# A change to a kernel

A Trainium2 kernel in raw Bass. Each change is traced through the code before it is run; then its result is given, and at the end why.

## The inputs

From the reference program:

~~~python
D_MODEL = 1024
BATCH = 1
SEQ = 1024
DEPTH = 2
CHUNK = 64
N_META = 16
N_A_LAYERS = DEPTH // 2
N_B_LAYERS = DEPTH - N_A_LAYERS
GDN_HEADS = 8
GDN_HEAD_DIM = 128
GDN_WIDTH = GDN_HEADS * GDN_HEAD_DIM
CONV_WIDTH = 4
SB_HEADS = 16
SB_HEAD_DIM = 64
SB_WIDTH = SB_HEADS * SB_HEAD_DIM
SB_BLOCK = 128
D_FF = -(-(8 * D_MODEL) // (3 * 256)) * 256
GDN_IN_COLS = 4 * GDN_WIDTH + 2 * GDN_HEADS
EPS = 1e-6
kernel_name = "yoco_gdn_stickbreaking_hybrid"
_drawn_inputs = setup_inputs
def setup_inputs(seed: int = 0) -> dict:
    key = jax.random.key(seed)
    ks = jax.random.split(key, 20)
    f32 = jnp.float32
    dense = lambda k, shape, fan_in: jax.random.normal(k, shape, f32) * (fan_in ** -0.5)
    gain = lambda k, shape: 1.0 + 0.02 * jax.random.normal(k, shape, f32)
    dt = jnp.exp(jax.random.uniform(ks[5], (N_A_LAYERS, GDN_HEADS), f32, math.log(1e-3), math.log(1e-1)))
    return {
        "x": jax.random.normal(ks[0], (BATCH, SEQ, D_MODEL), f32),
        "meta_tokens": jax.random.normal(ks[1], (N_META, D_MODEL), f32),
        "gdn_norm_g": gain(ks[2], (N_A_LAYERS, D_MODEL)),
        "gdn_w_in": dense(ks[3], (N_A_LAYERS, D_MODEL, GDN_IN_COLS), D_MODEL),
        "gdn_conv_w": dense(ks[4], (N_A_LAYERS, CONV_WIDTH, 3 * GDN_WIDTH), CONV_WIDTH),
        "gdn_a_log": jnp.log(jax.random.uniform(ks[6], (N_A_LAYERS, GDN_HEADS), f32, 1.0, 16.0)),
        "gdn_dt_bias": dt + jnp.log(-jnp.expm1(-dt)),
        "gdn_onorm_g": gain(ks[7], (N_A_LAYERS, GDN_HEAD_DIM)),
        "gdn_w_out": dense(ks[8], (N_A_LAYERS, GDN_WIDTH, D_MODEL), GDN_WIDTH),
        "kv_norm_g": gain(ks[9], (D_MODEL,)),
        "w_kv": dense(ks[10], (D_MODEL, 2 * SB_WIDTH), D_MODEL),
        "sb_norm_g": gain(ks[11], (N_B_LAYERS, D_MODEL)),
        "sb_w_q": dense(ks[12], (N_B_LAYERS, D_MODEL, SB_WIDTH), D_MODEL),
        "sb_w_o": dense(ks[13], (N_B_LAYERS, SB_WIDTH, D_MODEL), SB_WIDTH),
        "ffn_norm_g": gain(ks[14], (DEPTH, D_MODEL)),
        "ffn_w_gate_up": dense(ks[15], (DEPTH, D_MODEL, 2 * D_FF), D_MODEL),
        "ffn_w_down": dense(ks[16], (DEPTH, D_FF, D_MODEL), D_FF),
        "final_norm_g": gain(ks[17], (D_MODEL,)),
    }
def setup_inputs(seed=0):
    import zlib
    import numpy as np
    out = dict(_drawn_inputs(seed))
    spreads = {}
    factors = {'gdn_onorm_g': 4.438,
     'kv_norm_g': 5.395,
     'sb_norm_g': 8.0,
     'ffn_norm_g': 3.021,
     'final_norm_g': 2.872}
    for name, (base, spread) in spreads.items():
        noise = np.random.default_rng([zlib.crc32(name.encode()), seed]).standard_normal(out[name].shape)
        drawn = base * np.exp(spread * noise) if base else spread * noise
        out[name] = __import__('jax').numpy.asarray(drawn.astype(out[name].dtype))
    for name, factor in factors.items():
        out[name] = (out[name] * factor).astype(out[name].dtype)
    return out
~~~

## The kernel

This version passes the check below. Parts that the changes do not touch are left out, as marked.

~~~python
import concourse.bass as bass
from concourse import mybir
from contextlib import ExitStack
F32 = mybir.dt.float32
F32R = mybir.dt.float32r
BF16 = mybir.dt.bfloat16
ALU = mybir.AluOpType
ACT = mybir.ActivationFunctionType
D = 1024
KT = D // 128
SEQ = 1024
META = 16
L = SEQ + META
# ... lines 14 to 17 left out
NC = L // C
# ... lines 19 to 23 left out
QB = SEQ // 128
PAIRS = 8
ALL_CH = [(0, 348), (348, 346), (694, 346)]
SEQ_CH = [(META, 512), (META + 512, 512)]
SEQ_NCH = [(META + 256 * i, 256) for i in range(4)]
# ... lines 29 to 49 left out
    rest = C - full * 2 * b
    return ([(0, full, 2 * b)] if full else []) + ([(full * 2 * b, 1, rest)] if rest else [])
CONSTS = 5 + sum(3 if w > 1 << v else 1 for v in range(LEVELS) for _, _, w in level_blocks(1 << v))
def pair_groups():
    gs = [("V", 0, 0, 4, "act"), ("V", 0, 4, 4, "act"), ("V", 0, 8, 1, "act")]
    for u in range(2 * QB):
        i = u % QB
        gs.append(("W", u, 0, min(4, i + 1), "act"))
# ... lines 58 to 64 stand in the diff
def copied(n, engine):
    return sum(g[4] == engine for g in GROUPS[:n])
Z0 = (3 * 512, 0)
def group_numbers(kind, u=0):
    return [n for n, g in enumerate(GROUPS) if g[0] == kind and g[1] == u]
def down_banks(nch):
    return list(range(2 * nch, 8)) + list(range(nch, 2 * nch))
def trunk(nc, x, meta_tokens, gdn_norm_g, gdn_w_in, gdn_conv_w, gdn_a_log, gdn_dt_bias, gdn_onorm_g,
          gdn_w_out, kv_norm_g, w_kv, sb_norm_g, sb_w_q, sb_w_o, ffn_norm_g, ffn_w_gate_up,
          ffn_w_down, final_norm_g, out):
    ds = bass.ds
    s_in = nc.dram_tensor("s_in", (NC, 128, 32 * C), F32).ap()
    s_kv = nc.dram_tensor("s_kv", (16, 128, L), F32).ap()
    s_q = nc.dram_tensor("s_q", (8, 128, SEQ), F32).ap()
# ... lines 79 to 87 left out
    with ctx:
        def sem(name):
            return ctx.enter_context(nc.semaphore(name))
        def keep(name, shape, dt=F32):
            return ctx.enter_context(nc.sbuf_tensor(name, shape, dt))
        hT = keep("hT", [128, KT, L])
        XH = keep("XH", [128, KT, L], F32R)
        XL = keep("XL", [128, KT, L], F32R)
# ... lines 96 to 110 left out
        with ExitStack() as a:
# ... lines 112 to 120 left out
            with ExitStack() as b:
                cin = b.enter_context(nc.sbuf_tensor("cin", [128, L + 3], F32))
                cac = b.enter_context(nc.sbuf_tensor("cac", [128, L], F32))
                obuf = b.enter_context(nc.sbuf_tensor("obuf", [128, 2, L], F32))
            with ExitStack() as b:
                gact = b.enter_context(nc.sbuf_tensor("gact", [128, L], F32))
                aact = b.enter_context(nc.sbuf_tensor("aact", [128, L], F32))
                AH = b.enter_context(nc.sbuf_tensor("AH", [128, 2, L], F32R))
                AL = b.enter_context(nc.sbuf_tensor("AL", [128, 2, L], F32R))
# ... lines 130 to 133 left out
        with ExitStack() as a:
# ... lines 135 to 142 left out
            B = [{n: core(f"{n}{g}", s) for n, s in [
# ... lines 144 to 146 left out
                ("X", [C, GW]), ("V", [C, 512]), ("K", [C, 512]), ("Kd", [C, 512]),
                ("Ke", [C, 512]), ("u", [C, 512]), ("S", [128, 512]),
                ("o", [128, GW]), ("kdx", [C, HG])]} for g in range(2)]
            for b in B:
                b["tg"], b["WT"], b["on"] = b["X"], b["dec"], b["Qd"]
        with ExitStack() as a:
            def att(name, shape, dt=F32):
                return a.enter_context(nc.sbuf_tensor(name, shape, dt))
            kraw = [att(f"kraw{i}", [128, L]) for i in range(2)]
            qraw = [att(f"qraw{i}", [128, SEQ]) for i in range(2)]
            KH = [att(f"KH{i}", [128, L], F32R) for i in range(2)]
            KL = [att(f"KL{i}", [128, L], F32R) for i in range(2)]
            QS = [att(f"QS{i}", [128, SEQ], F32R) for i in range(2)]
            vT = att("vT", [128, L])
            Vt = att("Vt", [128, 9, 128])
            kp = [att(f"kp{i}", [128, L]) for i in range(2)]
            sg = [att(f"sg{i}", [128, L]) for i in range(2)]
            Pr = [att(f"Pr{i}", [128, L + 1]) for i in range(2)]
# ... lines 165 to 171 stand in the diff
        raw_in = [sem(f"raw_in{s}") for s in range(6)]
        w_hi = sem("w_hi")
        w_lo = sem("w_lo")
        mm_chunk = sem("mm_chunk")
        taken = sem("taken")
        d_mm = sem("d_mm")
        d_add = sem("d_add")
        sq_r, ss_r, r_r, xn_r, xh_r, xl_r = (sem(n) for n in (
            "sq_r", "ss_r", "r_r", "xn_r", "xh_r", "xl_r"))
        ssln, cin0, c_dt = sem("ssln"), sem("cin0"), sem("c_dt")
        x_in, p_in, cst, cst2, x_tr, x_cpa, x_cpv, p_tr, p_cp = (sem(n) for n in (
            "x_in", "p_in", "cst", "cst2", "x_tr", "x_cpa", "x_cpv", "p_tr", "p_cp"))
        ab_in, ab_h, ab_l, ab_mm, ab_cp, sml = (sem(n) for n in (
            "ab_in", "ab_h", "ab_l", "ab_mm", "ab_cp", "sml"))
        conv = sem("conv")
        ob = sem("ob")
        stored = [sem("stored0"), sem("stored1")]
        silu_g, act_a, act_h, act_l = (sem(n) for n in ("silu_g", "act_a", "act_h", "act_l"))
        o_tr, o_cpa, o_cpv, o_out = sem("o_tr"), sem("o_cpa"), sem("o_cpv"), [sem("o_out0"), sem("o_out1")]
# ... lines 191 to 194 left out
            NORMS[name] = (chs, n0, col)
            n0 += len(chs)
        XL0 = {n: NORMS[n][1] for n in NORMS}
        def xn_needed(norm, ph, ch):
            return XL0[norm] + (ch + 1) * (len(NORMS[norm][0]) // ph.nch)
        cs = {}
        for n in ("sq tg ss gb rn eg kn dm qd dmm dec kk tr att nt0 kt kde nt lt u1 t1p t1 x xc tu u "
                  "wt wtc up us op sp sm2 snew oc osq oss orn on1 on2 oh ol").split():
# ... lines 203 to 210 stand in the diff
            w = {P_GO: w_go, P_KV: w_kvv, P_Q: w_q, P_O: w_o}[ph]
            return w[:, :, ds(j * 128, 128)]
        def slot3(t):
            return t[:, :].rearrange("p (k n) -> p k n", k=KT)
        def ffn_jobs(layer, g, last=False):
            gu, dn = w_gu[layer], w_dn[layer]
            col = g * 256
            return [gu[:, :, ds(FF + col, 128)], gu[:, :, ds(col + 128, 128)],
                    gu[:, :, ds(FF + col + 128, 128)],
                    None if last else gu[:, :, ds(col + 256, 128)], (dn, g * 2), (dn, g * 2 + 1)]
        @block.sync
        def _(sp):
# ... lines 223 to 228 left out
            sp.dma_start(xin[0:META, 8, :], meta_tokens).then_inc(x_in, 16)
# ... lines 230 to 236 left out
            with sp.Fori(0, GH - 1) as h:
                for s in range(4):
                    sp.wait_ge(w_lo, h * 4 + s + 1)
                    sp.dma_start(slot3(raw[s]), w_in[:, :, ds(h * 128 + s * D + 128, 128)]).then_inc(raw_in[s], 16)
# ... lines 241 to 245 left out
            with sp.Fori(0, NC) as c:
                for g in range(2):
                    sp.wait_ge(cs["kn"][g], c)
                    sp.wait_ge(cs["sq"][g], c)
                    sp.wait_ge(cs["tr"][g], c)
                sp.dma_start(Xc[:, :, :], s_in[ds(c, 1), :, 0:24 * C].rearrange("a p (t j) -> p (a t) j", j=C)).then_inc(c_load, 16)
                for g in range(2):
                    sp.wait_ge(cs["on2"][g], c)
                sp.dma_start(Gt[:, :, :], s_in[ds(c, 1), :, 24 * C:32 * C].rearrange("a p (t j) -> p (a t) j", j=C)).then_inc(c_gate, 16)
            for g in range(2):
                sp.wait_ge(cs["ol"][g], NC)
# ... lines 257 to 264 left out
            def ffn(ph, layer):
                sp.wait_ge(w_lo, ph.job0)
                sp.dma_start(slot3(raw[0]), w_gu[layer][:, :, 0:128]).then_inc(raw_in[0], 16)
                def group(g, first, last):
                    for i, src in enumerate(ffn_jobs(layer, g, last)):
                        if src is None:
                            continue
                        s = (1 + i - (last and i > 3)) % 6
                        if not (first and s):
                            sp.wait_ge(w_lo, g * 6 + (ph.job0 + 1 + i - (last and i > 3) - 5))
                        dst = raw[s]
                        if isinstance(src, tuple):
                            sp.dma_start(dst[:, :], src[0][ds(src[1], 1)].rearrange("a p n -> p (a n)")).then_inc(raw_in[s], 16)
                        else:
                            sp.dma_start(slot3(dst), src).then_inc(raw_in[s], 16)
                group(0, True, False)
                with sp.Fori(1, FG - 1) as g:
                    group(g, False, False)
                group(FG - 1, False, True)
# ... lines 284 to 290 left out
            def load_head(j, b):
                for half in range(2):
                    rows = slice(64 * half, 64 * half + 64)
                    sp.dma_start(kraw[b][rows, :], s_kv[ds(j, 1), 64 * b:64 * b + 64].rearrange("a p n -> p (a n)")).then_inc(t_load[b], 16)
                    sp.dma_start(qraw[b][rows, :], s_q[ds(j, 1), 64 * b:64 * b + 64].rearrange("a p n -> p (a n)")).then_inc(t_load[b], 16)
            def load_v(j):
                sp.dma_start(vT[:, :], s_kv[ds(j + 8, 1)].rearrange("a p n -> p (a n)")).then_inc(t_vload, 16)
            load_head(0, 0)
            load_v(0)
            load_head(0, 1)
            with sp.Fori(0, PAIRS - 1) as i:
                sp.wait_ge(t_lo, i * 4 + 2)
                load_head(i + 1, 0)
                sp.wait_ge(t_tr, i * NGR + 3)
# ... lines 305 to 311 stand in the diff
                sp.wait_ge(o_cpa, t + 1)
                sp.wait_ge(o_cpv, t + 1)
                sp.dma_start(out[0, t * 128:(t + 1) * 128, :], fo[:, t % 2, :]).then_inc(o_out[t % 2], 16)
            for b in range(2):
                sp.wait_ge(o_out[b], 16 * QB // 2)
            for b in range(2):
                sp.wait_ge(stored[b], 16 * 28)
        @block.gpsimd
        def _(pool):
# ... lines 321 to 359 left out
            with pool.Fori(0, GH) as h:
# ... lines 361 to 370 left out
            with pool.Fori(0, NC) as c:
# ... lines 372 to 377 left out
                pool.tensor_copy(cur[:, :], sm[:, ds(c, 1), :].rearrange("p a n -> p (a n)")).then_inc(c_cur, 1)
                pool.wait_ge(c_load, c * 16 + 16)
                pool.wait_ge(c_cur, c + 1)
                for g in range(2):
# ... lines 382 to 385 left out
                    pool.tensor_tensor(b["sq"][:, :, :].rearrange("p w (h j) -> p w h j", h=HG), src, src,
                                       ALU.mult).then_inc(cs["sq"][g], 1)
                    pool.wait_ge(cs["gb"][g], c)
                    pool.tensor_tensor(b["tg"][:, :].rearrange("p (h j) -> p h j", h=HG),
                                       tri[:, :].unsqueeze(1).broadcast_to([C, HG, C]),
                                       cur[:, 32 + HG * g:32 + HG * g + HG].unsqueeze(2).broadcast_to([C, HG, C]),
                                       ALU.mult).then_inc(cs["tg"][g], 1)
# ... lines 393 to 398 left out
                for g in range(2):
# ... lines 400 to 402 left out
                    pool.tensor_tensor(nt3, nt3, cur[:, 8 + HG * g:8 + HG * g + HG].unsqueeze(2).broadcast_to([C, HG, C]),
                                       ALU.mult).then_inc(cs["nt"][g], 1)
                for v in range(LEVELS):
                    for g in range(2):
# ... lines 407 to 415 left out
                        pool.tensor_tensor(b["LT"][:, v % LTB, :].rearrange("p (h j) -> p h j", h=HG),
                                           b["NT"][:, :].rearrange("p (h j) -> p h j", h=HG),
                                           lvl[:, v, :].unsqueeze(1).broadcast_to([C, HG, C]),
                                           ALU.mult).then_inc(cs["lt"][g], 1)
                        if v == 2:
# ... lines 421 to 423 left out
                            pool.tensor_tensor(b["Kd"][:, :].rearrange("p (h d) -> p h d", h=HG), k3,
                                               b["kdx"][:, :].unsqueeze(2).broadcast_to([C, HG, 128]),
                                               ALU.mult).then_inc(cs["kde"][g], 1)
                            pool.tensor_tensor(b["Ke"][:, :].rearrange("p (h d) -> p h d", h=HG), k3,
                                               cur[:, 24 + HG * g:24 + HG * g + HG].unsqueeze(2).broadcast_to([C, HG, 128]),
                                               ALU.mult).then_inc(cs["kde"][g], 1)
                for g in range(2):
# ... lines 431 to 434 left out
                    pool.tensor_tensor(s3, s3, egl.broadcast_to([128, HG, 128]), ALU.mult).then_inc(cs["sm2"][g], 1)
                for g in range(2):
                    b = B[g]
                    pool.wait_ge(cs["oc"][g], c + 1)
                    pool.tensor_tensor(b["sq"][:, 0, :], b["o"][:, :], b["o"][:, :], ALU.mult).then_inc(cs["osq"][g], 1)
            for g in range(2):
                pool.wait_ge(cs["ol"][g], NC)
            with pool.Fori(0, 4) as i:
                for s in range(4):
                    pool.wait_ge(taken, i * 12 + (TAKEN0[P_KV] + 3 * (s + 1)))
                    pool.dma_start(s_kv[ds(i * 4 + s, 1)].rearrange("a p n -> p (a n)"), obuf[:, s % 2, :]).then_inc(stored[s % 2], 16)
            with pool.Fori(0, 2) as i:
                for s in range(4):
                    pool.wait_ge(taken, i * 8 + (TAKEN0[P_Q] + 2 * (s + 1)))
                    pool.dma_start(s_q[ds(i * 4 + s, 1)].rearrange("a p n -> p (a n)"), obuf[:, s % 2, 0:SEQ]).then_inc(stored[s % 2], 16)
            for b in range(2):
                pool.wait_ge(stored[b], 16 * 28)
# ... lines 452 to 479 stand in the diff
                act.wait_ge(raw_in[s], count)
                act.activation(WH[s][:, :], raw[s][:, :], ACT.Copy).then_inc(w_hi, 1)
            def norm(name, h_ready):
                chs, n0, _ = NORMS[name]
                for j, (t0, n) in enumerate(chs):
                    h_ready(act, j)
                    act.wait_ge(ss_r, n0 + j)
# ... lines 487 to 491 left out
                    act.activation(r, PS[:, j, 0:n], ACT.Ln, bias=epsc[:, 0:1], scale=1.0 / D).then_inc(ssln, 1)
                    act.wait_ge(ssln, n0 + j + 1)
                    act.activation(r, r, ACT.Exp, scale=-0.5).then_inc(r_r, 1)
                    act.wait_ge(xn_r, n0 + j + 1)
                    if name != "fin":
                        act.activation(XH[:, :, t0:t0 + n], xnb[:, :, 0:n], ACT.Copy).then_inc(xh_r, 1)
            for t in range(9):
                n = META if t == 8 else 128
                t0 = 0 if t == 8 else META + 128 * t
                act.wait_ge(x_tr, 2 * t + 1)
                act.activation(hT[:, 0:4, t0:t0 + n],
                               PS[:, 2 * (t % 3), :].rearrange("p (k n) -> p k n", k=4)[:, :, 0:n], ACT.Copy).then_inc(x_cpa, 1)
# ... lines 504 to 506 left out
            act.activation(wabH[:, :, :], wab[:, :, :], ACT.Copy).then_inc(ab_h, 1)
            for s in range(4):
                hi(s, 16)
            act.wait_ge(xl_r, 3)
            def in_job(h, s, last):
                b = s % 2
                for ch, (t0, n) in enumerate(ALL_CH):
                    act.wait_ge(mm_chunk, h * 12 + (3 * s + ch + 1))
                    src = PS[:, 3 * b + ch, 0:n]
                    if s < 3:
                        act.activation(cin[:, 3 + t0:3 + t0 + n], src, ACT.Copy).then_inc(taken, 1)
# ... lines 518 to 521 left out
                if not last:
                    hi(s, h * 16 + 32)
# ... lines 524 to 527 left out
            with act.Fori(0, GH - 1) as h:
# ... lines 529 to 534 left out
            act.activation(t80[1][:, :, :], t80[1][:, :, :], ACT.Exp, scale=-1.0).then_inc(sml, 1)
            act.activation(t80[2][:, :, :], ab[:, :, 8:16], ACT.Exp, scale=-1.0).then_inc(sml, 1)
# ... lines 537 to 540 left out
            act.activation(sm[:, :, 0:8], PS[0:C, 7, 0:8 * NC].rearrange("p (c h) -> p c h", h=8), ACT.Copy).then_inc(sml, 1)
            act.wait_ge(sml, 14)
            act.activation(t80[3][:, :, :], sm[:, :, 0:8], ACT.Exp).then_inc(sml, 1)
            with act.Fori(0, NC) as c:
                for g in range(2):
# ... lines 546 to 550 left out
                    act.activation(b["rr"][:, :, :], b["rr"][:, :, :], ACT.Exp, scale=-0.5).then_inc(cs["rn"][g], 1)
# ... lines 552 to 559 left out
                for g in range(2):
                    b = B[g]
                    act.wait_ge(cs["tr"][g], c + 1)
                    act.activation(b["K"][:, :], PS[0:C, 4 * g + 2, :], ACT.Copy)
                    act.activation(b["V"][:, :], PS[0:C, 4 * g + 3, :], ACT.Copy).then_inc(cs["kt"][g], 1)
                for v in range(LEVELS - 1):
                    for g in range(2):
                        b = B[g]
                        act.wait_ge(cs["x"][g], c * (LEVELS - 1) + v + 1)
                        act.activation(b["X"][:, :], PS[0:C, 4 * g + 1, 0:GW], ACT.Copy).then_inc(cs["xc"][g], 1)
                for g in range(2):
                    b = B[g]
                    act.wait_ge(cs["wt"][g], c + 1)
                    act.activation(b["WT"][:, :], PS[:, 4 * g, 0:GW], ACT.Copy).then_inc(cs["wtc"][g], 1)
                for g in range(2):
                    b = B[g]
                    act.wait_ge(cs["op"][g], c + 1)
                    act.activation(b["o"][:, :], PS[:, 4 * g + 2, 0:GW], ACT.Copy).then_inc(cs["oc"][g], 1)
                for g in range(2):
                    b = B[g]
                    act.wait_ge(cs["oss"][g], c + 1)
                    act.activation(b["rr"][:, 0, :], PS[:, 4 * g, 0:GW], ACT.Ln, bias=epsc[:, 0:1], scale=1.0 / GD).then_inc(cs["orn"][g], 1)
                    act.wait_ge(cs["orn"][g], c * 2 + 1)
                    act.activation(b["rr"][:, 0, :], b["rr"][:, 0, :], ACT.Exp, scale=-0.5).then_inc(cs["orn"][g], 1)
                for g in range(2):
                    b = B[g]
                    act.wait_ge(cs["on2"][g], c + 1)
                    act.activation(XH[:, HG * g:HG * g + HG, ds(c * C, C)],
                                   b["on"][:, :].rearrange("p (h j) -> p h j", h=HG), ACT.Copy).then_inc(cs["oh"][g], 1)
            for g in range(2):
                act.wait_ge(cs["ol"][g], NC)
# ... lines 591 to 598 left out
            def ffn(ph, layer, name, h_ready):
                nch, chs = ph.nch, ph.chunks
                t00 = chs[0][0]
                W = chs[-1][0] + chs[-1][1] - t00
# ... lines 603 to 605 left out
                def activate(g, t):
# ... lines 607 to 613 left out
                    act.activation(AH[:, t, 0:W], aact[:, 0:W], ACT.Copy).then_inc(act_h, 1)
                def body(g, nxt):
                    activate(g, 0)
                    activate(g, 1)
                    if nxt:
                        for s in (1, 2, 3, 4):
                            act.wait_ge(mm_chunk, g * (4 * nch) + (ph.mm0 + nch * (s + 1)))
                            hi(s, g * 16 + 16 * (ph.slot0[s] + 2))
                        act.wait_ge(d_mm, g * DU + (d0 + DU))
                        hi(5, g * 16 + 16 * (ph.slot0[5] + 2))
                    if nxt == 1:
                        hi(0, g * 16 + 16 * (ph.slot0[0] + 3))
                act.wait_ge(mm_chunk, ph.mm0)
                hi(0, 16 * (ph.slot0[0] + 1))
                norm(name, h_ready)
                for s in range(1, 6):
                    hi(s, 16 * (ph.slot0[s] + 1))
                act.wait_ge(mm_chunk, ph.mm0 + nch)
                hi(0, 16 * (ph.slot0[0] + 2))
                act.wait_ge(xl_r, XL0[name] + len(NORMS[name][0]))
                with act.Fori(0, FG - 2) as g:
# ... lines 635 to 641 left out
            def project(ph, name, tiles0):
                act.wait_ge(xl_r, XL0[name] + len(NORMS[name][0]))
                for l in range(ph.jobs):
                    b = l % 2
                    act.wait_ge(stored[b], 16 * ((tiles0 + l) // 2))
                    for ch, (t0, n) in enumerate(ph.chunks):
                        o0 = t0 - ph.chunks[0][0]
                        act.wait_ge(mm_chunk, ph.mm0 + ph.nch * l + ch + 1)
                        act.activation(obuf[:, b, o0:o0 + n], PS[:, ph.nch * b + ch, 0:n], ACT.Copy).then_inc(taken, 1)
                    next_split(ph, l)
            first_splits(P_KV)
            act.wait_ge(d_mm, 24 * FG)
            norm("kv", lambda e, j: e.wait_ge(d_add, 24 * (FG - 1) + 8 * (j + 1)))
            project(P_KV, "kv", 32)
            first_splits(P_Q)
            for b in range(2):
                act.wait_ge(stored[b], 16 * 24)
# ... lines 659 to 681 stand in the diff
                dst = Vt if kind == "V" else wT[u % 2]
                act.activation(dst[0:rows, k0:k0 + nb, :], src[0:rows], ACT.Copy).then_inc(t_ca, 1)
            def split_head(j, b):
                act.wait_ge(t_load[b], j * 64 + 64)
                act.activation(KH[b][:, :], kraw[b][:, :], ACT.Copy).then_inc(t_hi, 1)
                act.activation(QS[b][:, :], qraw[b][:, :], ACT.Copy).then_inc(t_hi, 1)
            def pair(j, last):
# ... lines 689 to 699 stand in the diff
                        split_head(j + 1, 0)
                if not last:
                    split_head(j + 1, 1)
                head_out(j, 1)
                for n in group_numbers("O"):
                    copy_group(j, n)
            def head_out(j, b):
                free(act, t_pv, j * 16 + (8 * b + 8))
                act.activation(ot[:, :, 64 * b:64 * b + 64], PS[:, 7, :].rearrange("p (i d) -> p i d", d=64), ACT.Copy).then_inc(t_o, 1)
# ... lines 709 to 719 stand in the diff
            ffn(P_F1, 1, "f1", lambda e, j: e.wait_ge(taken, TAKEN0[P_O] + P_O.mm))
            act.wait_ge(d_mm, 24 * FG + 16 * FG)
            norm("fin", lambda e, j: e.wait_ge(d_add, 24 * FG + 16 * (FG - 1) + 8 * (j // 2 + 1)))
            for t in range(QB):
                act.wait_ge(o_tr, 2 * t + 1)
                if t >= 2:
                    act.wait_ge(o_out[t % 2], 16 * (t // 2))
                act.activation(fo[:, t % 2, 0:512], PS[:, 4 + 2 * (t % 2), :], ACT.Copy).then_inc(o_cpa, 1)
        @block.vector
        def _(dve):
            own = {"n": 0}
            def norm(name):
                chs, n0, col = NORMS[name]
                for j, (t0, n) in enumerate(chs):
# ... lines 734 to 737 left out
                    if name == "fin":
                        for m in range(KT):
                            dst = hT[:, m, t0:t0 + n]
                            x_ = dve.scalar_tensor_tensor(dst, hT[:, m, t0:t0 + n], pvec[:, col + m:col + m + 1],
                                                          rs[:, (n0 + j) % 2, 0:n], ALU.mult, ALU.mult)
                        x_.then_inc(xn_r, 1)
                        continue
                    for m in range(KT):
                        x_ = dve.scalar_tensor_tensor(xnb[:, m, 0:n], hT[:, m, t0:t0 + n], pvec[:, col + m:col + m + 1],
                                                      rs[:, (n0 + j) % 2, 0:n], ALU.mult, ALU.mult)
# ... lines 748 to 750 left out
                    dve.tensor_tensor(XL[:, :, t0:t0 + n], xnb[:, :, 0:n], XH[:, :, t0:t0 + n].bitcast(F32),
                                      ALU.subtract).then_inc(xl_r, 1)
            def lo(s, count):
                dve.wait_ge(w_hi, count)
                dve.tensor_tensor(WL[s][:, :], raw[s][:, :], WH[s][:, :].bitcast(F32), ALU.subtract).then_inc(w_lo, 1)
            for t in range(9):
                n = META if t == 8 else 128
                t0 = 0 if t == 8 else META + 128 * t
# ... lines 759 to 767 left out
            dve.tensor_tensor(wabL[:, :, :], wab[:, :, :], wabH[:, :, :].bitcast(F32), ALU.subtract).then_inc(ab_l, 1)
# ... lines 769 to 800 left out
            dve.scalar_tensor_tensor(t80[1][:, :, :], t80[0][:, :, :], -1.0, t80[0][:, :, :], ALU.mult, ALU.max).then_inc(sml, 1)
# ... lines 802 to 807 left out
            dve.scalar_tensor_tensor(sm[:, :, 32:40], t80[0][:, :, :], -1.0, alog[:, :].unsqueeze(1).broadcast_to([C, NC, 8]),
                                     ALU.mult, ALU.mult).then_inc(sml, 1)
            dve.reciprocal(sm[:, :, 16:24], t80[2][:, :, :]).then_inc(sml, 1)
            dve.wait_ge(sml, 11)
            dve.tensor_scalar(sm[:, :, 8:16], sm[:, :, 16:24], -1.0, None, ALU.mult).then_inc(sml, 1)
            dve.wait_ge(sml, 15)
            dve.tensor_scalar(sm[:, :, 24:32], t80[3][:, :, :], -1.0, None, ALU.mult).then_inc(sml, 1)
            with dve.Fori(0, NC) as c:
                dve.wait_ge(c_cur, c + 1)
                dve.wait_ge(c_load, c * 16 + 16)
                for g in range(2):
# ... lines 819 to 827 left out
                    dve.tensor_tensor(b["kdx"][:, :].unsqueeze(2), gb[:, :, C - 1:C], gj, ALU.subtract).then_inc(cs["dm"][g], 1)
                    dve.wait_ge(cs["rn"][g], c * 2 + 2)
                    dve.tensor_tensor(b["KQ"][:, 0, :], k3, b["rr"][:, 1, :], ALU.mult)
                    dve.scalar_tensor_tensor(b["KQ"][:, 1, :], q3, GD ** -0.5, b["rr"][:, 0, :], ALU.mult, ALU.mult).then_inc(cs["kn"][g], 1)
                    dve.wait_ge(cs["kn"][g], c + 1)
                    dve.wait_ge(cs["eg"][g], c + 1)
                    dve.tensor_tensor(b["Qd"][:, :], b["KQ"][:, 1, :], b["EG"][:, :], ALU.mult).then_inc(cs["qd"][g], 1)
                for g in range(2):
# ... lines 836 to 839 left out
                    dve.tensor_tensor(b["NT"][:, :], PS[0:C, 4 * g, 0:GW], b["dec"][0:C, :], ALU.mult).then_inc(cs["nt0"][g], 1)
                    dve.tensor_tensor(b["attn"][:, :], PS[0:C, 4 * g + 1, 0:GW], b["dec"][0:C, :], ALU.mult).then_inc(cs["att"][g], 1)
# ... lines 842 to 860 left out
                for g in range(2):
                    b = B[g]
                    dve.wait_ge(cs["up"][g], c + 1)
                    dve.tensor_tensor(b["u"][:, :].rearrange("p (h d) -> p h d", h=HG),
                                      PS[0:C, 4 * g + 1, :].rearrange("p (h d) -> p h d", h=HG),
                                      cur[:, 16 + HG * g:16 + HG * g + HG].unsqueeze(2).broadcast_to([C, HG, 128]),
                                      ALU.mult).then_inc(cs["us"][g], 1)
# ... lines 868 to 871 left out
                    dve.tensor_tensor(b["S"][:, :], PS[:, 4 * g + 3, :], b["S"][:, :], ALU.add).then_inc(cs["snew"][g], 1)
                dve.wait_ge(c_gate, c * 16 + 16)
                for g in range(2):
# ... lines 875 to 877 left out
                    dve.tensor_tensor(b["on"][:, :], b["o"][:, :], b["rr"][:, 0, :], ALU.mult).then_inc(cs["on1"][g], 1)
                    dve.wait_ge(cs["on1"][g], c + 1)
                    dve.scalar_tensor_tensor(b["on"][:, :], b["on"][:, :], pvec[:, ON:ON + 1],
                                             Gt[:, HG * g:HG * g + HG, :].rearrange("p h j -> p (h j)"),
                                             ALU.mult, ALU.mult).then_inc(cs["on2"][g], 1)
                for g in range(2):
                    b = B[g]
                    dve.wait_ge(cs["on2"][g], c + 1)
                    dve.wait_ge(cs["oh"][g], c + 1)
                    dst = slice(HG * g, HG * g + HG)
                    dve.tensor_tensor(XL[:, dst, ds(c * C, C)], v3(b["on"][:, :]),
                                      XH[:, dst, ds(c * C, C)].bitcast(F32), ALU.subtract).then_inc(cs["ol"][g], 1)
# ... lines 890 to 899 left out
            def ffn(ph, layer):
                nch, chs = ph.nch, ph.chunks
                t00 = chs[0][0]
                W = chs[-1][0] + chs[-1][1] - t00
# ... lines 904 to 911 left out
                lo(0, ph.job0 + 7)
                def tile(g, t):
                    for ch, (t0, n) in enumerate(chs):
# ... lines 915 to 920 left out
                        dve.tensor_tensor(aact[:, o], PS[:, nch + ch, 0:n], gact[:, o], ALU.mult).then_inc(act_a, 1)
                    dve.wait_ge(act_h, g * 2 + (t + 1 + 2 * FG * layer))
                    dve.wait_ge(act_a, g * (2 * nch) + (a0 + nch * (t + 1)))
                    dve.tensor_tensor(AL[:, t, 0:W], aact[:, 0:W], AH[:, t, 0:W].bitcast(F32), ALU.subtract).then_inc(act_l, 1)
                def body(g, nxt):
# ... lines 926 to 928 left out
                    if nxt:
                        for k, s in enumerate((1, 2, 3, 4)):
                            lo(s, g * 6 + (j + k + 1))
# ... lines 932 to 939 left out
                    if nxt:
                        lo(5, g * 6 + (j + 5))
                    if nxt == 1:
                        lo(0, g * 6 + (j + 6))
                with dve.Fori(0, FG - 2) as g:
# ... lines 945 to 947 left out
            for g in range(2):
                dve.wait_ge(cs["ol"][g], NC)
            add_phase(P_GO)
            ffn(P_F0, 0)
            for s in range(4):
                lo(s, P_KV.job0 + s + 1)
            norm("kv")
            for l in range(P_KV.jobs - 4):
                lo(l % 4, P_KV.job0 + l + 5)
            for s in range(4):
                lo(s, P_Q.job0 + s + 1)
            norm("sb")
            for l in range(P_Q.jobs - 4):
# ... lines 961 to 967 stand in the diff
                    if engine != "dve":
                        continue
                    rows = META if k0 == 8 else 128
                    dve.wait_ge(t_tr, j * NGR + (n + 1))
# ... lines 972 to 992 stand in the diff
            for t in range(QB):
                dve.wait_ge(o_tr, 2 * t + 2)
                if t >= 2:
                    dve.wait_ge(o_out[t % 2], 16 * (t // 2))
                dve.tensor_copy(fo[:, t % 2, 512:1024], PS[:, 5 + 2 * (t % 2), :]).then_inc(o_cpv, 1)
        @block.tensor
        def _(pe):
            def norm(name):
                chs, n0, _ = NORMS[name]
                for j, (t0, n) in enumerate(chs):
# ... lines 1003 to 1006 left out
            def chunk(s, bank, t0, n):
                for k in range(KT):
                    wh, wl = WH[s][:, 128 * k:128 * k + 128], WL[s][:, 128 * k:128 * k + 128]
                    xh, xl = XH[:, k, t0:t0 + n], XL[:, k, t0:t0 + n]
                    pe.matmul(PS[:, bank, 0:n], wl, xh, start=(k == 0), stop=False)
                    pe.matmul(PS[:, bank, 0:n], wh, xl, start=False, stop=False)
                    m = pe.matmul(PS[:, bank, 0:n], wh, xh, start=False, stop=(k == KT - 1))
# ... lines 1014 to 1016 left out
            for t in range(9):
                n = META if t == 8 else 128
# ... lines 1019 to 1036 left out
            for c in range(NC):
                for k in range(KT):
                    xh, xl = XH[:, k, c * C:(c + 1) * C], XL[:, k, c * C:(c + 1) * C]
# ... lines 1040 to 1059 left out
            with pe.Fori(0, NC) as c:
# ... lines 1061 to 1070 left out
                for g in range(2):
# ... lines 1072 to 1085 left out
                    m.then_inc(cs["tr"][g], 1)
# ... lines 1087 to 1093 left out
                for v in range(LEVELS - 1):
                    for g in range(2):
                        b, p0 = B[g], 4 * g
                        if v == 0:
                            pe.wait_ge(cs["t1"][g], c + 1)
                            pe.wait_ge(cs["u1"][g], c + 1)
                            pe.wait_ge(cs["att"][g], c + 1)
# ... lines 1101 to 1117 left out
                for g in range(2):
# ... lines 1119 to 1123 left out
                    m.then_inc(cs["wt"][g], 1)
# ... lines 1125 to 1149 left out
            for g in range(2):
                pe.wait_ge(cs["ol"][g], NC)
# ... lines 1152 to 1162 left out
            def ffn(ph, layer, name):
# ... lines 1164 to 1188 left out
                def body(g, last):
                    j = ph.job0 + 1
                    for k, (s, bank0) in enumerate(((1, nch), (2, 0), (3, nch), (4, 0))):
                        if k == 3 and last:
# ... lines 1193 to 1202 left out
                        for ch, (t0, n) in enumerate(chs):
                            chunk(s, bank0 + ch, t0, n)
                    if last:
# ... lines 1206 to 1210 left out
                with pe.Fori(0, FG - 1) as g:
# ... lines 1212 to 1220 left out
            PSf = PS[:, :, :].rearrange("p b n -> p (b n)")
            pe.wait_ge(taken, TAKEN0[P_O])
            def scores(j, u):
                h, i, b = u // QB % 2, u % QB, u % 2
                n, q = META + 128 * (i + 1), QS[h][:, 128 * i:128 * i + 128]
                if i == 0:
                    pe.wait_ge(t_lo, j * 4 + (2 * (u // QB) + 2))
                if u >= 2:
                    pe.wait_ge(t_sg, j * 16 + (u - 1))
                for c0 in range(0, n, 512):
                    c1 = min(c0 + 512, n)
                    m0 = max(c0, n - 128)
                    z = PSf[:, Z0[b] + c0:Z0[b] + c1]
                    pe.matmul(z, q, KL[h][:, c0:c1], start=True, stop=False)
                    m = pe.matmul(z, q, KH[h][:, c0:c1], start=False, stop=m0 >= c1)
                    if m0 < c1:
                        m = pe.matmul(PSf[:, Z0[b] + m0:Z0[b] + c1], identb[:, :], maskb[:, m0 - n + 128:c1 - n + 128],
                                      start=False, stop=True)
                m.then_inc(t_z, 1)
# ... lines 1240 to 1250 stand in the diff
                    if kind == "O":
                        rn = 128
                    m = pe.transpose(PS[0:rn, 5 + n % 2, 128 * (k - k0):128 * (k - k0) + 128], src, ident[:, :])
                m.then_inc(t_tr, 1)
            def weigh(j, u):
                i, h = u % QB, u // QB
                gs = group_numbers("W", u)
                for n in gs:
                    _, _, k0, nb, engine = GROUPS[n]
# ... lines 1260 to 1266 stand in the diff
                        rn = META if k == 8 else 128
                        m = pe.matmul(PS[:, 7, 64 * i:64 * i + 64], wT[u % 2][0:rn, k, :], Vt[0:rn, k, 64 * h:64 * h + 64],
                                      start=(k == 0), stop=(n == gs[-1]))
                m.then_inc(t_pv, 1)
            def pair(j, last):
                pe.wait_ge(t_vload, j * 16 + 16)
# ... lines 1273 to 1284 stand in the diff
                weigh(j, 2 * QB - 1)
                pe.wait_ge(t_o, j * 2 + 2)
                for n in group_numbers("O"):
                    group(j, n)
            pe.sem_inc(t_pv, 1)
            scores(0, 0)
            scores(0, 1)
# ... lines 1292 to 1298 stand in the diff
            norm("fin")
            for t in range(QB):
                if t == 0:
                    pe.wait_ge(d_add, 24 * FG + 16 * FG)
                pe.wait_ge(xn_r, XL0["fin"] + t // 2 + 1)
                if t >= 2:
                    pe.wait_ge(o_cpa, t - 1)
                    pe.wait_ge(o_cpv, t - 1)
                for half in range(2):
                    for k in range(4):
                        m = pe.transpose(PS[:, 4 + 2 * (t % 2) + half, 128 * k:128 * k + 128],
                                         hT[:, 4 * half + k, META + 128 * t:META + 128 * t + 128], ident[:, :])
# ... lines 1311 to 1314 left out
def kernel(**inputs):
# ... lines 1316 to 1325 left out
    out = nc.dram_tensor("out_0", (1, SEQ, D), _mybir.dt.float32, kind="ExternalOutput").ap()
# ... lines 1327 to 1329 left out
~~~

## The check

Each version is built for the chip and then run in the instruction-level simulator with its race detector on. The run must end, and the outputs must be finite and agree with the reference within bounds. A version can fail by a data race, a semaphore race, a deadlock, NaN or inf, wrong values, a read of memory that it has not written, or a refusal by the build. The simulator fills memory that was never written with NaN and refuses most reads of bytes that still belong to an earlier tile.

## Change 1, to the kernel above

~~~diff
--- before.py
+++ after.py
@@ -58,7 +58,7 @@
         if i > 3:
             gs.append(("W", u, 4, i - 3, "dve"))
         gs.append(("W", u, 8, 1, "dve"))
-    return gs + [("O", 0, 0, 3, "act"), ("O", 0, 3, 3, "act"), ("O", 0, 6, 2, "act")]
+    return gs + [("O", 0, 0, 3, "dve"), ("O", 0, 3, 3, "dve"), ("O", 0, 6, 2, "dve")]
 GROUPS = pair_groups()
 NGR = len(GROUPS)
 assert NGR % 2 == 0
@@ -165,7 +165,6 @@
             wt = [att(f"wt{i}", [128, L]) for i in range(2)]
             wT = [att(f"wT{i}", [128, 9, 128]) for i in range(2)]
             ot = att("ot", [128, QB, 128])
-            oT = att("oT", [128, SEQ])
         with ExitStack() as a:
             fo = a.enter_context(nc.sbuf_tensor("fo", [128, 2, D], F32))
         PS = ctx.enter_context(nc.psum_tensor("PS", [128, 8, 512], F32))
@@ -203,8 +202,8 @@
             cs[n] = [sem(f"c_{n}{g}") for g in range(2)]
         c_load, c_gate, c_cur, c_s0 = sem("c_load"), sem("c_gate"), sem("c_cur"), sem("c_s0")
         t_load = [sem("t_load0"), sem("t_load1")]
-        (t_vload, t_hi, t_lo, t_z, t_kp, t_sg, t_p, t_w, t_tr, t_ca, t_cd, t_pv, t_o, t_oh, t_ol, t_one) = (
-            sem(f"t_{n}") for n in "vload hi lo z kp sg p w tr ca cd pv o oh ol one".split())
+        (t_vload, t_hi, t_lo, t_z, t_kp, t_sg, t_p, t_w, t_tr, t_ca, t_cd, t_pv, t_o, t_oh, t_one) = (
+            sem(f"t_{n}") for n in "vload hi lo z kp sg p w tr ca cd pv o oh one".split())
         def free(eng, s, n):
             eng.wait_ge(s, n + 1)
         def weights_of(ph, j, layer=0):
@@ -305,7 +304,7 @@
                 load_v(i + 1)
                 sp.wait_ge(t_lo, i * 4 + 4)
                 load_head(i + 1, 1)
-            free(sp, t_ol, PAIRS)
+            free(sp, t_cd, PAIRS * copied(NGR, "dve"))
             plain(P_O)
             ffn(P_F1, 1)
             for t in range(QB):
@@ -452,28 +451,14 @@
             pool.wait_ge(mm_chunk, P_O.mm0)
             for b in range(2):
                 pool.memset(Pr[b][:, L:L + 1], 1.0).then_inc(t_one, 1)
-            def split_head(j, b):
-                pool.wait_ge(t_hi, j * 4 + (2 * b + 2))
-                pool.tensor_tensor(KL[b][:, :], kraw[b][:, :], KH[b][:, :].bitcast(F32), ALU.subtract).then_inc(t_lo, 1)
-                pool.wait_ge(t_lo, j * 4 + (2 * b + 1))
-                pool.tensor_tensor(QS[b][64:128, :], qraw[b][64:128, :], QS[b][64:128, :].bitcast(F32),
-                                   ALU.subtract).then_inc(t_lo, 1)
-                pool.wait_ge(t_lo, j * 4 + (2 * b + 2))
-            def result(j):
-                xh, xl = (X[:, ds(j, 1), META:L].rearrange("p a n -> p (a n)") for X in (XH, XL))
-                free(pool, t_ca, (j + 1) * copied(NGR, "act"))
-                pool.wait_ge(t_one, 2)
-                pool.tensor_copy(xh, oT[:, :]).then_inc(t_oh, 1)
-                pool.wait_ge(t_oh, j + 1)
-                pool.tensor_tensor(xl, oT[:, :], xh.bitcast(F32), ALU.subtract).then_inc(t_ol, 1)
-            pool.sem_inc(t_ol, 1)
-            split_head(0, 0)
-            split_head(0, 1)
-            with pool.Fori(0, PAIRS - 1) as i:
-                split_head(i + 1, 0)
-                split_head(i + 1, 1)
-                result(i)
-            result(PAIRS - 1)
+            pool.sem_inc(t_w, 1)
+            with pool.Fori(0, PAIRS) as j:
+                for u in range(2 * QB):
+                    b, n = u % 2, META + 128 * (u % QB + 1)
+                    free(pool, t_p, j * 16 + (u + 1))
+                    pool.wait_ge(t_sg, j * 16 + (u + 1))
+                    pool.wait_ge(t_tr, j * NGR + (group_numbers("W", u - 2)[-1] + 1 if u >= 2 else 1))
+                    pool.tensor_tensor(wt[b][:, 0:n], Pr[b][:, L - n + 1:L + 1], sg[b][:, 0:n], ALU.mult).then_inc(t_w, 1)
         @block.scalar
         def _(act):
             def hi(s, count):
@@ -659,23 +644,25 @@
             norm("sb", lambda e, j: None)
             project(P_Q, "sb", 48)
             PSf = PS[:, :, :].rearrange("p b n -> p (b n)")
-            def sigmoids(j, u):
-                i, b = u % QB, u % 2
-                n = META + 128 * (i + 1)
-                z = PSf[:, Z0[b]:Z0[b] + n]
+            def keep_part(j, u):
+                b, n = u % 2, META + 128 * (u % QB + 1)
                 act.wait_ge(t_z, j * 16 + (u + 1))
-                free(act, t_p, j * 16 + max(u - 1, 0))
-                act.activation(kp[b][:, 0:n], z, ACT.Sigmoid, scale=-0.125).then_inc(t_kp, 1)
-                free(act, t_w, j * 16 + max(u - 1, 0))
-                act.activation(sg[b][:, 0:n], z, ACT.Sigmoid, scale=0.125).then_inc(t_sg, 1)
+                if u >= 2:
+                    free(act, t_p, j * 16 + (u - 1))
+                act.activation(kp[b][:, 0:n], PSf[:, Z0[b]:Z0[b] + n], ACT.Sigmoid, scale=-0.125).then_inc(t_kp, 1)
+            def take_part(j, u):
+                b, n = u % 2, META + 128 * (u % QB + 1)
+                if u >= 2:
+                    free(act, t_w, j * 16 + (u - 1))
+                act.activation(sg[b][:, 0:n], PSf[:, Z0[b]:Z0[b] + n], ACT.Sigmoid, scale=0.125).then_inc(t_sg, 1)
             def copy_group(j, n):
                 kind, u, k0, nb, _ = GROUPS[n]
                 src = PS[:, 5 + n % 2, 0:128 * nb].rearrange("p (k n) -> p k n", n=128)
                 rows = META if k0 == 8 else 128
                 act.wait_ge(t_tr, j * NGR + (n + 1))
                 if kind == "O":
-                    free(act, t_ol, j)
-                    act.activation(oT[:, 128 * k0:128 * (k0 + nb)], PS[:, 5 + n % 2, 0:128 * nb], ACT.Copy).then_inc(t_ca, 1)
+                    act.activation(XH[:, ds(j, 1), META + 128 * k0:META + 128 * (k0 + nb)].rearrange("p a n -> p (a n)"),
+                                   PS[:, 5 + n % 2, 0:128 * nb], ACT.Copy).then_inc(t_oh, 1)
                     return
                 if kind == "W":
                     free(act, t_pv, j * 16 + max(u - 1, 0))
@@ -689,11 +676,14 @@
                 for n in group_numbers("V"):
                     copy_group(j, n)
                 for u in range(2 * QB):
-                    if not (last and u == 2 * QB - 1):
-                        sigmoids(j, u + 1)
+                    ahead = not (last and u + 2 >= 2 * QB)
+                    if ahead:
+                        keep_part(j, u + 2)
                     for n in group_numbers("W", u):
                         if GROUPS[n][4] == "act":
                             copy_group(j, n)
+                    if ahead:
+                        take_part(j, u + 2)
                     if u == QB:
                         head_out(j, 0)
                     if u == QB + 1 and not last:
@@ -709,11 +699,12 @@
             act.sem_inc(t_ca, 1)
             split_head(0, 0)
             split_head(0, 1)
-            sigmoids(0, 0)
+            for u in range(2):
+                keep_part(0, u)
+                take_part(0, u)
             with act.Fori(0, PAIRS - 1) as j:
                 pair(j, False)
             pair(PAIRS - 1, True)
-            free(act, t_ol, PAIRS)
             first_splits(P_O)
             for l in range(P_O.jobs):
                 next_split(P_O, l)
@@ -961,7 +952,12 @@
                 lo(l % 4, P_Q.job0 + l + 5)
             dve.wait_ge(t_one, 2)
             dve.sem_inc(t_p, 1)
-            dve.sem_inc(t_w, 1)
+            dve.sem_inc(t_cd, 1)
+            def split_head(j, b):
+                dve.wait_ge(t_hi, j * 4 + (2 * b + 2))
+                dve.tensor_tensor(KL[b][:, :], kraw[b][:, :], KH[b][:, :].bitcast(F32), ALU.subtract).then_inc(t_lo, 1)
+                dve.tensor_tensor(QS[b][64:128, :], qraw[b][64:128, :], QS[b][64:128, :].bitcast(F32),
+                                  ALU.subtract).then_inc(t_lo, 1)
             def copy_groups(j, u):
                 for n in group_numbers("W", u):
                     _, _, k0, nb, engine = GROUPS[n]
@@ -972,21 +968,30 @@
                     free(dve, t_pv, j * 16 + max(u - 1, 0))
                     dve.tensor_copy(wT[u % 2][0:rows, k0:k0 + nb, :],
                                     PS[0:rows, 5 + n % 2, 0:128 * nb].rearrange("p (k n) -> p k n", n=128)).then_inc(t_cd, 1)
-            with dve.Fori(0, PAIRS) as j:
+            def pair(j, last):
                 for u in range(2 * QB):
-                    i, b = u % QB, u % 2
-                    n = META + 128 * (i + 1)
+                    b, n = u % 2, META + 128 * (u % QB + 1)
                     dve.wait_ge(t_kp, j * 16 + (u + 1))
-                    free(dve, t_w, j * 16 + u)
+                    free(dve, t_w, j * 16 + max(u - 1, 0))
                     dve.tensor_tensor_scan(Pr[b][:, L - n:L][:, ::-1], kp[b][:, 0:n][:, ::-1], kp[b][:, 0:n][:, ::-1], 1.0,
                                            ALU.mult, ALU.bypass).then_inc(t_p, 1)
-                    free(dve, t_p, j * 16 + (u + 1))
-                    dve.wait_ge(t_sg, j * 16 + (u + 1))
-                    dve.wait_ge(t_tr, j * NGR + (group_numbers("W", u - 2)[-1] + 1 if u >= 2 else 1))
-                    dve.tensor_tensor(wt[b][:, 0:n], Pr[b][:, L - n + 1:L + 1], sg[b][:, 0:n], ALU.mult).then_inc(t_w, 1)
                     if u:
                         copy_groups(j, u - 1)
+                    if u == 1:
+                        split_head(j, 1)
+                    if u == QB + 2 and not last:
+                        split_head(j + 1, 0)
                 copy_groups(j, 2 * QB - 1)
+                for k, n in enumerate(group_numbers("O")):
+                    _, _, k0, nb, _ = GROUPS[n]
+                    xh, xl = (X[:, ds(j, 1), META + 128 * k0:META + 128 * (k0 + nb)].rearrange("p a n -> p (a n)")
+                              for X in (XH, XL))
+                    dve.wait_ge(t_oh, j * 3 + (k + 1))
+                    dve.tensor_tensor(xl, PS[:, 5 + n % 2, 0:128 * nb], xh.bitcast(F32), ALU.subtract).then_inc(t_cd, 1)
+            split_head(0, 0)
+            with dve.Fori(0, PAIRS - 1) as j:
+                pair(j, False)
+            pair(PAIRS - 1, True)
             add_phase(P_O)
             ffn(P_F1, 1)
             norm("fin")
@@ -1240,11 +1245,11 @@
             def group(j, n):
                 kind, u, k0, nb, _ = GROUPS[n]
                 if n < 2:
-                    free(pe, t_ca, j * copied(NGR, "act"))
+                    free(pe, t_cd, j * copied(NGR, "dve"))
                 elif GROUPS[n - 2][4] == "act":
                     free(pe, t_ca, j * copied(NGR, "act") + copied(n - 1, "act"))
                 else:
-                    pe.wait_ge(t_cd, j * copied(NGR, "dve") + copied(n - 1, "dve"))
+                    free(pe, t_cd, j * copied(NGR, "dve") + copied(n - 1, "dve"))
                 for k in range(k0, k0 + nb):
                     r0, rn = (0, META) if k == 8 else (META + 128 * k, 128)
                     src = {"V": vT[:, r0:r0 + rn], "W": wt[u % 2][:, r0:r0 + rn], "O": ot[:, min(k, 7), :]}[kind]
@@ -1260,7 +1265,7 @@
                     if engine == "act":
                         free(pe, t_ca, j * copied(NGR, "act") + copied(n + 1, "act"))
                     else:
-                        pe.wait_ge(t_cd, j * copied(NGR, "dve") + copied(n + 1, "dve"))
+                        free(pe, t_cd, j * copied(NGR, "dve") + copied(n + 1, "dve"))
                     if u == QB and n == gs[0]:
                         pe.wait_ge(t_o, j * 2 + 1)
                     for k in range(k0, k0 + nb):
@@ -1273,12 +1278,10 @@
                 for n in group_numbers("V"):
                     group(j, n)
                 for u in range(2 * QB):
-                    pe.wait_ge(t_w, j * 16 + (u + 2))
-                    ns = group_numbers("W", u)
-                    group(j, ns[0])
                     if not (last and u + 2 >= 2 * QB):
                         scores(j, u + 2)
-                    for n in ns[1:]:
+                    pe.wait_ge(t_w, j * 16 + (u + 2))
+                    for n in group_numbers("W", u):
                         group(j, n)
                     if u:
                         weigh(j, u - 1)
@@ -1292,7 +1295,7 @@
             with pe.Fori(0, PAIRS - 1) as j:
                 pair(j, False)
             pair(PAIRS - 1, True)
-            free(pe, t_ol, PAIRS)
+            free(pe, t_cd, PAIRS * copied(NGR, "dve"))
             dense(P_O, None)
             norm("f1")
             ffn(P_F1, 1, "f1")
~~~

### Trace

1. Hunks in order.
 - `pair_groups`: the O groups become "dve".
 - `oT` and `t_ol` are removed; the semaphore tuple shrinks.
 - SP: the final wait moves from `t_ol` to `t_cd`.
 - Pool: `split_head` and `result` go; the product into `wt` comes in, with `t_w`.
 - ACT: `sigmoids` splits into `keep_part` and `take_part`, two units ahead. O copies go into `XH` with `t_oh`. The `t_ol` wait goes.
 - DVE: gains `split_head` and the `XL` subtract, loses the product, and seeds `t_cd`.
 - PE: `free(pe, t_cd, ...)` in `group` and `weigh`; `scores(j, u + 2)` moves to the front of the trip; the last wait changes.

2. Names and counts. The tuple has 15 names and the string has 15 words. Groups: V has 3; each head has 4 units of two groups (i = 0..3) and 4 of three, so 20, and 40 for both; O has 3. NGR = 46, even. "act" is 3 + 16 = 19, "dve" is 24 + 3 = 27. ACT increments `t_ca` for V and W only, 19, because O returns after `t_oh`. DVE increments `t_cd` 24 times in `copy_groups` and 3 times for O. The seed makes the final value 1 + 216 = 217, which is what `free(sp, t_cd, PAIRS * 27)` asks. No printed line still reads `oT` or `t_ol`.

3. Is the seed of `t_cd` matched everywhere? `group` for n < 2, `group` for n >= 2 and `weigh` all use `free`, which adds 1. The waits on `t_ca` were already `free`. The counts agree.

4. O groups in PSUM. n = 43, 44, 45 use banks 6, 5, 6. Group 43 waits for group 41 (dve, bank 6) and 44 for 42 (bank 5). Group 45 waits `t_cd >= 27j + copied(44) + 1`, which counts the subtract of group 43. ACT reads bank 6 and increments `t_oh`; DVE waits `t_oh >= 3j + k + 1` before reading the same bank. The PSUM page makes even two overlapping reads of one bank × quadrant a collision, so this wait matters, and it is present. In the next pair n = 0 and n = 1 wait for all 27.

5. Operands of the O path. `XH[:, ds(j,1), META+128*k0 : META+128*(k0+nb)]` ends at 16 + 1024 = 1040 = L for k0 = 6, nb = 2. The width equals `128*nb` in PSUM. The subtract has one PSUM input and one SBUF input, which the PSUM page allows, and its output is SBUF. `xh` is the rounded value of the same bank, so `xl` is the right remainder. Apart from that subtract nobody reads `XH` or `XL` in this phase: P_Q's matmuls precede `mm_chunk >= P_O.mm0`, which leads to `t_one`.

6. Is the product's `wt` correctly ordered on Pool? For u the waits are `t_p >= 16j+u+2` (seed plus scans 0..u), `t_sg >= 16j+u+1`, and `t_tr` past the last W group of u-2. At u = 0 and u = 1, `t_tr >= 46j+1` means V group 0 of this pair, issued after every W transpose of pair j-1, and matmuls complete in order. Column L of `Pr` was written by Pool's own memset; the GPSIMD page says Pool order alone is no fence between cores. Here DVE waits `t_one >= 2` before any scan, and Pool waits on a scan's `t_p`, so completion of the memsets is carried by semaphores.

7. Reuse of `Pr`, `kp` and `sg`. Scan u waits `t_w >= 16j + max(u-1,0) + 1`. At u = 5 that is 16j + 5, seed plus products 0..3, so `Pr[1]` is free. `keep_part(u)` waits `t_p >= 16j+u`, scans through u-2. `take_part(u)` waits `t_w >= 16j+u`, products through u-2. At the far end u = 17: `t_w >= 16j+17`, product 15, the last user of `sg[1]`. All match.

8. First trips lack the wait: `if u >= 2`. Could `keep_part(0,0)` write `kp[0]` while older owners of those bytes are active? It waits `t_z >= 1`. PE's `scores(0,0)` waits `t_lo >= 2`, and both increments come from DVE's `split_head(0,0)`, issued behind `dve.wait_ge(t_one, 2)`. The former guard is thus reached through `t_z`. Unit 1 follows on the same queues.

9. `split_head` on DVE. `t_lo` order: (0,0) gives 2, (0,1) at u = 1 gives 4, (1,0) at u = 10 gives 6. SP's `t_lo >= 4i+2` and `4i+4` and PE's `4j + 2*(u//QB) + 2` follow this order. The two DVE instructions have disjoint data, so the dropped wait between them guards nothing. Overwriting KL[0], QS[0] in pair j: `t_hi` comes from ACT at u = 9, after `keep_part(11)` saw scores 11 complete, so head 0 is read out. For head 1, ACT's split comes after `keep_part(17)` saw scores through 17.

10. Score banks. Even units need at most 912 columns from 1536, banks 3 and 4; odd units at most 1040 from 0, banks 0 to 2. Banks 5 to 7 stay clear. `scores(u+2)` waits `t_sg >= 16j+u+1`, so `take_part(u)` is done, and the earlier `keep_part(u)` precedes it in ACT's FIFO.

11. Deadlock, middle trip u = 9. PE: scores(11) needs take 9, from ACT trip 7. It then waits for product 9: scan 9 and take 9 exist. W(9) is groups with i = 1. ACT trip 9: keep 11 needs scores 11 and scan 9; the copy needs PE's group and weigh(7), from PE trip 8; take 11 needs product 9; then split (j+1,0). DVE at u = 10: scan 10, copy of unit 9, then `t_hi`, supplied by ACT trip 9. No loop.

12. Three-group unit, u = 15. The third group waits for ACT's copy of the first. ACT trip 15 first does keep 17, needing scores 17 (already issued by PE at the start of its trip) and scan 15. PE's weigh(15) needs `copy_groups(15)`, which stands outside the loop and needs no further scan. `scores(j,16)` at PE trip 14 needs `t_lo >= 4j+6`, done by DVE at u = 10. ACT's head-1 split needs a load released by `t_lo >= 4j+4`, from DVE u = 1. The last pair skips keep, take and scores for u+2 >= 16 on both sides.

13. `head_out(j,0)` at ACT trip 8 needs weigh(7), in PE trip 8, which needs DVE's copy of unit 7 after scan 8; keep 8 was ACT trip 6. PE's weigh(8) waits `t_o`, so bank 7 is safe. O transposes wait `t_o >= 2j+2`; the next write of `ot` follows ACT's `t_tr` waits for those transposes.

14. Hand-over. ACT lost `free(act, t_ol, PAIRS)`, but `hi` waits `raw_in`, whose P_O load follows SP's `t_cd >= 217`. The body of `first_splits` is left out; `hi` is printed with that wait. PE waits 217 as well, which includes every `t_oh`, so `XH`, `XL` and the banks are settled before `dense(P_O)`.

15. Weighing. No fault was found in counts, reuse, banks or order. The riskiest new access is the pair of reads of one O bank by ACT and DVE, closed by `dve.wait_ge(t_oh, j * 3 + (k + 1))`; the unguarded first `kp` write comes next, closed through `t_lo` and `t_z`. The forecast is that the version passes.

Verdict before the run: it passes the check (chance of passing: 88 in 100).

### Result

The version passed the check.

## Why change 1 passed

A near version failed with a data race:

~~~text
PsumBankConflict: PSUM bank conflict (core 0): PE WRITE(PS) and the earlier DVE READ(PS) both use PSUM bank 5, partitions 0-31, and nothing orders them: the earlier instruction is DVE instruction #1290 and engine PE is only synchronized with DVE instructions through #1289.
Prior Instruction I-3757 : DVE TensorTensor out=[dt.float32r@XL_set:R[DVE_tmp_3764][[8320, 128], [1, 384]]] in=[dt.float32@PS_set+2560:[[4096, 128], [1, 384]], dt.float32@XH_set:R[DVE_tmp_3762][[8320, 128], [1, 384]]] op=AluOpType.subtract  update:S[t_cd]++1
[cut]
~~~

From that version to this one:

~~~diff
--- before.py
+++ after.py
@@ -305,5 +305,5 @@
                 sp.wait_ge(t_lo, i * 4 + 4)
                 load_head(i + 1, 1)
-            sp.wait_ge(t_cd, PAIRS * copied(NGR, "dve"))
+            free(sp, t_cd, PAIRS * copied(NGR, "dve"))
             plain(P_O)
             ffn(P_F1, 1)
@@ -953,4 +953,5 @@
             dve.wait_ge(t_one, 2)
             dve.sem_inc(t_p, 1)
+            dve.sem_inc(t_cd, 1)
             def split_head(j, b):
                 dve.wait_ge(t_hi, j * 4 + (2 * b + 2))
@@ -1245,9 +1246,9 @@
                 kind, u, k0, nb, _ = GROUPS[n]
                 if n < 2:
-                    free(pe, t_ca, j * copied(NGR, "act"))
+                    free(pe, t_cd, j * copied(NGR, "dve"))
                 elif GROUPS[n - 2][4] == "act":
                     free(pe, t_ca, j * copied(NGR, "act") + copied(n - 1, "act"))
                 else:
-                    pe.wait_ge(t_cd, j * copied(NGR, "dve") + copied(n - 1, "dve"))
+                    free(pe, t_cd, j * copied(NGR, "dve") + copied(n - 1, "dve"))
                 for k in range(k0, k0 + nb):
                     r0, rn = (0, META) if k == 8 else (META + 128 * k, 128)
@@ -1265,5 +1266,5 @@
                         free(pe, t_ca, j * copied(NGR, "act") + copied(n + 1, "act"))
                     else:
-                        pe.wait_ge(t_cd, j * copied(NGR, "dve") + copied(n + 1, "dve"))
+                        free(pe, t_cd, j * copied(NGR, "dve") + copied(n + 1, "dve"))
                     if u == QB and n == gs[0]:
                         pe.wait_ge(t_o, j * 2 + 1)
@@ -1295,5 +1296,5 @@
                 pair(j, False)
             pair(PAIRS - 1, True)
-            pe.wait_ge(t_cd, PAIRS * copied(NGR, "dve"))
+            free(pe, t_cd, PAIRS * copied(NGR, "dve"))
             dense(P_O, None)
             norm("f1")
~~~

The O groups are where this could most easily have broken. ACT still reads each of them, but DVE now reads them last, and the next pair's first transposes reuse their banks. Groups 43, 44 and 45 use banks 6, 5 and 6 (`5 + n % 2`), and group 0 of the next pair uses bank 5. Its guard is `free(pe, t_cd, j * copied(NGR, "dve"))`. With `dve.sem_inc(t_cd, 1)` this is `t_cd >= 27j + 1`, so the previous pair's three subtracts are complete.

The near version kept `free(pe, t_ca, j * copied(NGR, "act"))`. ACT's O copies raise `t_oh`, so `t_ca` counts only the 19 V and W copies and says nothing of the subtracts.

Its message fits. The read at `PS_set+2560` is 5*512, bank 5, with 384 = 3*128 columns. That is group 44 with `nb` 3, instruction #1290. PE was synchronized through #1289, likely group 43's subtract, which group 45 had waited for. The PE instruction is not named; it is likely group 0 of the next pair.

In the kernel before the change the `t_ca` guard sufficed, because ACT made the O copies and incremented `t_ca`. The message states the conflict. The PSUM page supplies the rule: two engines must not use one bank × quadrant at once. On a chip that collision raises an error and corrupts reads (not run).

The trace in hindsight. The forecast was right. Step 4 decided it: it set out banks 6, 5, 6 and closed the reuse with "In the next pair n = 0 and n = 1 wait for all 27". Steps 2 and 3 supply the counts: 19 and 27 of 46, and a seeded end value of 217. The closing step ranked the ACT and DVE reads of one O bank as riskiest, while the near version broke at the next pair's PE write, which step 4 had covered. The pass settles, for the simulator, the first `kp` write of step 8 and the deadlock walks of steps 11 to 13. Step 14 rested partly on the left-out body of `first_splits`.

To carry over. When the last read of a PSUM bank moves to another engine, recheck each wait that guards the bank's next write, the first groups of the next loop trip included, and confirm that its semaphore is raised by the new reader, or by an engine that has itself waited for that read.
